# A change to a kernel

A Trainium2 kernel in Tile for eight cores. Each change is traced through the code before it is run; then its result is given, and at the end why.

## The inputs

From the reference program:

~~~python
D_MODEL = 1024
BATCH = 1
SEQ = 256
DEPTH = 2
N_A_LAYERS = DEPTH // 2
N_B_LAYERS = DEPTH - N_A_LAYERS
PLE_DIM = 256
NORM_EPS = 1e-6
GDN_HEADS = 8
GDN_HEAD_DIM = 128
GDN_KEY_DIM = GDN_HEADS * GDN_HEAD_DIM
GDN_VALUE_DIM = GDN_HEADS * GDN_HEAD_DIM
GDN_CONV = 4
GDN_CHUNK = 64
GDN_QKV_DIM = 2 * GDN_KEY_DIM + GDN_VALUE_DIM
GDN_IN_DIM = GDN_QKV_DIM + GDN_VALUE_DIM + 2 * GDN_HEADS
SB_Q_HEADS = 16
SB_KV_HEADS = 4
SB_GROUP = SB_Q_HEADS // SB_KV_HEADS
SB_HEAD_DIM = 64
SB_BLOCK = 128
MOE_GROUPS = 4
MOE_EXPERTS_PER_GROUP = 8
MOE_N_EXPERTS = MOE_GROUPS * MOE_EXPERTS_PER_GROUP
MOE_TOP_K = 2
MOE_D_EXPERT = 256
kernel_name = "yoco_gdn_stickbreak_hmoe"
~~~

The reference program's inputs, by name, type and shape, before any split over the cores:

~~~text
x: bfloat16 [1, 256, 1024]
p: bfloat16 [2, 1, 256, 256]
attn_norm: bfloat16 [2, 1024]
moe_norm: bfloat16 [2, 1024]
ple_norm: bfloat16 [2, 1024]
gdn_w_in: bfloat16 [1, 1024, 4112]
gdn_conv: bfloat16 [1, 4, 3072]
gdn_a_log: bfloat16 [1, 8]
gdn_dt_bias: bfloat16 [1, 8]
gdn_o_norm: bfloat16 [1, 128]
gdn_w_out: bfloat16 [1, 1024, 1024]
kv_norm: bfloat16 [1024]
w_kv: bfloat16 [1024, 512]
sb_w_q: bfloat16 [1, 1024, 1024]
sb_w_out: bfloat16 [1, 1024, 1024]
moe_w_group: bfloat16 [2, 1024, 4]
moe_b_group: bfloat16 [2, 4]
moe_w_expert: bfloat16 [2, 1024, 32]
moe_b_expert: bfloat16 [2, 32]
moe_w_gate: bfloat16 [2, 4, 8, 1024, 256]
moe_w_up: bfloat16 [2, 4, 8, 1024, 256]
moe_w_down: bfloat16 [2, 4, 8, 256, 1024]
ple_w_gate: bfloat16 [2, 1024, 1024]
ple_w_proj: bfloat16 [2, 256, 1024]
final_norm: bfloat16 [1024]
~~~

## The kernel

This version passes the check below. Parts that the changes do not touch are left out, as marked.

~~~python
import math
import concourse.bass as bass
from concourse import mybir
from concourse.masks import make_identity
BF = mybir.dt.bfloat16
HF = mybir.dt.float16
F32 = mybir.dt.float32
I32 = mybir.dt.int32
AF = mybir.ActivationFunctionType
OP = mybir.AluOpType
AX = mybir.AxisListType
ET = mybir.EngineType
# ... lines 13 to 37 left out
def kernel(tc, ins, outs):
    nc = tc.nc
    V, S, G, T, SY = nc.vector, nc.scalar, nc.gpsimd, nc.tensor, nc.sync
    out = outs[0]
    with (
        tc.sbuf_pool(name="w", bufs=1) as W,
        tc.sbuf_pool(name="a", bufs=1) as A,
        tc.psum_pool(name="ps", bufs=6) as PS,
        tc.manual_schedule(),
    ):
# ... lines 48 to 50 left out
        def bank(dt=F32):
            n = 512 if dt == F32 else 1024
            return PS.tile([128, n], dt, name="bank", tag="bank", bufs=6)
# ... lines 54 to 61 left out
        S.dma_start(out=sm1[:], in_=ins["attn_norm"][0].rearrange("(k p) -> k p", p=128))
        w_in = D.tile([128, 4, 8, 128], BF, name="w_in")
        w_ab16 = D.tile([128, 8, 16], BF, name="w_ab16")
        S.dma_start(out=w_ab16[:], in_=wiv[:, :, 4096:4112])
        sc2 = D.tile([128, 2], BF, name="sc2")
        S.dma_start(out=sc2[:, 0:1], in_=ins["gdn_a_log"][0:1, :].broadcast_to([128, 1]))
        S.dma_start(out=sc2[:, 1:2], in_=ins["gdn_dt_bias"][0:1, :].broadcast_to([128, 1]))
# ... lines 69 to 171 left out
        V.tensor_copy(out=idb[:], in_=idf[:])
        idh = A.tile([128, 128], HF, name="idh")
        V.tensor_copy(out=idh[:], in_=idf[:])
# ... lines 175 to 192 left out
        def select(dst, src, cmp, fill, cm, step, base=0):
            G.affine_select(
                out=dst,
# ... lines 196 to 232 left out
        V.tensor_scalar(out=m_lo2[:], in0=m_lo[:], scalar1=NEG, scalar2=None, op0=OP.add)
        def evac(i, out_, in_):
            if i % 2 == 0:
                S.copy(out=out_, in_=in_)
            else:
                V.tensor_copy(out=out_, in_=in_)
        def dummy(n, w=512, dst=None):
            p = bank() if dst is None else dst
            for _ in range(n):
                T.matmul(p[:, 0:w], lhsT=warm[:, 0:128], rhs=warm[:, 0:w], start=True, stop=True)
# ... lines 243 to 252 left out
        dummy(5)
# ... lines 254 to 264 left out
        S.activation(out=junk[:, 1], in_=x_sb[:, 1, :], func=AF.Square, accum_out=ss0[:, 1:2])
        psx = [bank(BF) for _ in range(4)]
        where = {0: (0, 0), 1: (0, 1), 2: (1, 0), 3: (1, 1), 4: (2, 0), 5: (2, 1), 6: (3, 0), 7: (3, 1)}
        ps = bank(BF)
        T.transpose(ps[:, 0:8], sm1[:], idb[0:8, 0:8])
        g0 = D.tile([128, 8], F32, name="g0")
        V.tensor_copy(out=g0[:], in_=ps[:, 0:8])
# ... lines 272 to 280 left out
        def x_out(k):
# ... lines 282 to 285 left out
            else:
                S.activation(out=xT[:, k, :], in_=src, func=AF.Copy, scale=g0[:, k : k + 1])
        for k in (0, 1, 4, 2):
            x_out(k)
        V.tensor_scalar(out=ms0[:], in0=ss0[:], scalar1=1.0 / 1024, scalar2=EPS, op0=OP.mult, op1=OP.add)
# ... lines 291 to 294 left out
        V.tensor_copy(out=scf[:], in_=sc2[:])
        dummy(2)
# ... lines 297 to 322 left out
        ps = bank(BF)
        T.transpose(ps[:, 0:12], smc[:], idb[0:12, 0:12])
# ... lines 325 to 327 left out
        S.activation(out=nea[:], in_=scf[:, 0:1], func=AF.Exp)
        S.copy(out=rrow0[:], in_=prr[:, 0:256])
# ... lines 330 to 332 left out
        V.tensor_tensor(out=u[:, 0, :].unsqueeze(2), in0=pabv[:, :, bass.ds(pid_v, 1)], in1=rc, op=OP.mult)
# ... lines 334 to 341 left out
        V.tensor_scalar(out=u[:, 0, :], in0=u[:, 0, :], scalar1=scf[:, 1:2], scalar2=None, op0=OP.add)
        V.tensor_scalar(out=u[:, 1, :], in0=u[:, 1, :], scalar1=80.0, scalar2=None, op0=OP.min)
        V.tensor_copy(out=gc[:], in_=ps[:, 0:12])
        au = D.tile([128, 2], F32, name="au")
        S.activation(out=au[:], in_=u[:, 0, :], func=AF.Abs)
        S.activation(out=au[:], in_=au[:], func=AF.Exp, scale=-1.0)
        lu = D.tile([128, 2], F32, name="lu")
        S.activation(out=lu[:], in_=au[:], func=AF.Ln, bias=onest[:], scale=1.0)
        S.preload_act_table_set("exp_and_others")
        bi = D.tile([128, 2], F32, name="bi")
        S.activation(out=bi[:], in_=u[:, 1, :], func=AF.Exp)
# ... lines 353 to 364 left out
        def silu_th(p, name):
            th = D.tile([128, 256], F32, name=name + "_th")
            S.activation(out=th[:], in_=p[:, 0:256], func=AF.Tanh, scale=0.5)
# ... lines 368 to 376 left out
        V.scalar_tensor_tensor(out=sp[:], in0=u[:, 0, :], scalar=0.0, in1=lu[:], op0=OP.max, op1=OP.add)
        gst = D.tile([128, 2], F32, name="gst")
        V.tensor_scalar(out=gst[:], in0=sp[:], scalar1=nea[:], scalar2=-1.0, op0=OP.mult, op1=OP.mult)
# ... lines 380 to 388 left out
        dummy(1)
# ... lines 390 to 392 left out
        V.tensor_copy(out=cols[:, 0, :], in_=pg[:, 0:2])
        V.tensor_scalar(out=cols[:, 1, :], in0=pg[:, 0:2], scalar1=-1.0, scalar2=None, op0=OP.mult)
        S.activation(out=ksq[:], in_=k2[:], func=AF.Square)
        V.tensor_scalar(out=bi[:], in0=bi[:], scalar1=-1.0, scalar2=-1.0, op0=OP.mult, op1=OP.add)
        def rowmat(dst, cs, masks):
            if masks is not None:
                T.matmul(dst, lhsT=idh[:], rhs=masks, start=True, stop=False)
            for i, c in enumerate(cs):
                T.matmul(
                    dst[:, i * 128 : i * 128 + 128],
# ... lines 403 to 430 left out
        V.tensor_scalar(out=kn[:], in0=psk[:, 0:2], scalar1=4 * EPS, scalar2=None, op0=OP.add)
        V.reciprocal(out=s2[:], in_=s2[:])
# ... lines 433 to 469 left out
        S.activation(out=e_out[:, 0:128], in_=pe_o[:, 0:128], func=AF.Exp, bias=cols[:, 0, 0:1])
        S.activation(out=e_out[:, 128:384], in_=pe_o[:, 128:384], func=AF.Exp, bias=cols[:, 0, 1:2])
        rs = D.tile([128, 2], F32, name="rs")
        V.scalar_tensor_tensor(out=rs[:], in0=kq[:], scalar=-0.5, in1=s2[:], op0=OP.mult, op1=OP.mult)
# ... lines 474 to 498 left out
        def l_out(dst, i):
            b = int(i > 0)
            V.scalar_tensor_tensor(
                out=dst, in0=pgi[i], scalar=s2[:, b : b + 1], in1=eo[i], op0=OP.mult, op1=OP.mult
# ... lines 503 to 517 left out
        for a in range(2):
            S.activation(
                out=pvr[:, a * 128 : a * 128 + 128],
                in_=pv[:, a * 128 : a * 128 + 128],
                func=AF.Copy,
                scale=rs[:, a : a + 1],
# ... lines 524 to 538 left out
        for b in range(2):
            T.matmul(p1[b][:, 0:128], lhsT=idh[:], rhs=B8[:, b, 1, :], start=True, stop=False)
            T.matmul(p1[b][:, 0:128], lhsT=B8[:, b, 0, :], rhs=B8[:, b, 1, :], start=False, stop=True)
            S.copy(out=TT[:, b], in_=p1[b][:, 0:128])
# ... lines 543 to 548 left out
        py = bank()
# ... lines 550 to 558 left out
        S.copy(out=Y1[:], in_=py[:, 0:384])
# ... lines 560 to 575 left out
        S.activation(out=ea[:, 0:256], in_=pe_a[:, 0:256], func=AF.Exp, bias=cols[:, 1, 0:1])
        S.activation(out=ea[:, 256:384], in_=pe_a[:, 256:384], func=AF.Exp, bias=cols[:, 1, 1:2])
        p1 = [bank() for _ in range(2)]
        py = bank()
# ... lines 580 to 588 left out
        S.copy(out=Y2[:], in_=py[:, 0:384])
        z_half(0)
        r0h = D.tile([128, 2], F32, name="r0h")
        V.tensor_scalar(out=r0h[:], in0=rstd0[:], scalar1=0.5, scalar2=None, op0=OP.mult)
        ms4 = D.tile([128, 2], F32, name="ms4")
        V.tensor_scalar(out=ms4[:], in0=ms0[:], scalar1=4.0, scalar2=None, op0=OP.mult)
# ... lines 595 to 598 left out
        py = bank()
# ... lines 600 to 602 left out
        V.tensor_copy(out=E4[:].rearrange("p b c -> p (b c)"), in_=p1[:, 0:256])
        zth = D.tile([128, 256], F32, name="zth")
        for a in range(2):
            sl = slice(a * 128, a * 128 + 128)
            S.activation(out=zth[:, sl], in_=pz_[:, sl], func=AF.Tanh, scale=r0h[:, a : a + 1])
        apply(py, [E2[:, b, 1] for b in range(2)], Y2)
        S.copy(out=Y3[:], in_=py[:, 0:384])
# ... lines 610 to 613 left out
        S.activation(out=qsq[:], in_=q2[:], func=AF.Square, scale=math.sqrt(128 * EPS))
        at = D.tile([128, 384], HF, name="at")
        V.tensor_tensor(out=at[:], in0=pgq[:, 0:384], in1=ea[:], op=OP.mult)
# ... lines 617 to 619 left out
        py = bank()
        apply(py, [E4[:, b] for b in range(2)], Y3)
        V.tensor_copy(out=X[:], in_=py[:, 0:384])
        V.scalar_tensor_tensor(out=zg[:], in0=zth[:], scalar=1.0, in1=pz_[:, 0:256], op0=OP.add, op1=OP.mult)
# ... lines 624 to 636 left out
        V.tensor_copy(out=MT[:], in_=pm[:, 0:128])
# ... lines 638 to 643 left out
        on = D.tile([128, 256], HF, name="on")
        o_pay = [A.tile([128, 128], HF, name=f"o_pay{a}") for a in range(2)]
        pot = [bank(HF) for _ in range(2)]
        def out_sq(a):
            S.activation(
# ... lines 649 to 651 left out
                scale=math.sqrt(1.0 / 128),
                accum_out=so[:, a : a + 1],
            )
            S.activation(
                out=ro[:, a : a + 1], in_=so[:, a : a + 1], func=AF.Ln, scale=ms4[:, a : a + 1], bias=qe[:, a : a + 1]
            )
            S.activation(out=ro[:, a : a + 1], in_=ro[:, a : a + 1], func=AF.Exp, scale=-0.5)
        onf = D.tile([128, 1], F32, name="onf")
        V.tensor_copy(out=onf[:], in_=onc[:])
        out_sq(0)
        out_sq(1)
        dummy(4)
        for a in range(2):
# ... lines 665 to 669 left out
            if a == 0:
                S.activation(out=o_pay[a][:], in_=pot[a][:, 0:128], func=AF.Copy, scale=onf[:])
# ... lines 672 to 674 left out
        V.tensor_copy(out=x_c[:], in_=x_sb[:, :, bass.ds(pid_v * 128, 128)])
        gd_pool.__exit__(None, None, None)
        late_pool = tc.sbuf_pool(name="late", bufs=1)
        L = late_pool.__enter__()
# ... lines 679 to 684 left out
        def open_link(dsts):
            cm = tc.collective(replica_groups=GROUPS, shared_outs=[whole(d) for d in dsts], sems=len(dsts))
            cc = cm.__enter__()
            link.append((cm, cc))
# ... lines 689 to 692 left out
        def exchange(moves):
            cc = link[0][1]
            incs = []
            for d, s_, kind, pat in moves:
                sem = links[id(d)]
                incs.append(
# ... lines 699 to 706 left out
        def alltoall(dst, src):
            exchange([(dst, src, "rearrange", "R p S f -> S p R f")])
# ... lines 709 to 718 left out
        def share_h(accs, gain, name, kfac, loads, during):
# ... lines 720 to 742 left out
            allgather([m for a in range(2) for m in ((hT[a], pay[a], ROWS), (sT[a], spay[a], SAME))])
            gate((pay[1] if name == "m1" else sq)[0:1, 0:2].bitcast(F32))
            loads()
            hl = A.tile([128, 2, 256], HF, name=name + "hl", tag="hl", bufs=2)
            for a in range(2):
                sl = slice(a * 128, a * 128 + 128)
                S.copy(out=hl[:, 0, sl], in_=accs[a][:, 0:128])
                V.tensor_tensor(out=hl[:, 1, sl], in0=accs[a][:, 0:128], in1=hl[:, 0, sl], op=OP.subtract)
            during(hl)
            r = []
            for a in range(2):
                ss = A.tile([128, 1], F32, name=f"{name}ss{a}", tag=f"sh_ss{a}", bufs=2)
                V.tensor_reduce(out=ss[:], in_=sT[a][:].rearrange("p r t -> p t r"), axis=AX.X, op=OP.add)
                r.append(A.tile([128, 1], F32, name=f"{name}r{a}", tag=f"sh_r{a}", bufs=2))
                G.tensor_tensor(out=r[a][:], in0=ss[:], in1=mhalf[:, 0:1], op=OP.pow)
            return hT, hl, r
        def residual(accs, hl, which=(0, 1)):
            for a in which:
                for i in range(2):
                    T.matmul(
                        accs[a][:, 0:128],
                        lhsT=idh[:],
                        rhs=hl[:, i, a * 128 : a * 128 + 128],
                        start=i == 0,
                        stop=False,
                    )
        esel = A.tile([32, 32, SLOTS], HF, name="esel")
        gk8 = A.tile([128, 8], BF, name="gk8")
        smT = A.tile([128, 4], F32, name="smT")
        slot = A.tile([128, 1], F32, name="slot")
        b_row = A.tile([128, 2, 36], F32, name="b_row")
        w_q2 = W.tile([128, 8, 128], HF, name="w_q2")
        w_k2 = W.tile([128, 8, 2, 64], HF, name="w_k2")
        w_v2 = W.tile([128, 8, 64], HF, name="w_v2")
        def prep():
            ps = bank(BF)
            T.transpose(ps[:, 0:4], sm2[:], idb[0:4, 0:4])
            ps2 = bank()
            T.matmul(
                ps2[:, 0:72], lhsT=ones_b[0:1, :], rhs=b_r[:].rearrange("p l n -> p (l n)"), start=True, stop=True
            )
            V.tensor_copy(out=smT[:], in_=ps[:, 0:4])
            V.tensor_copy(out=b_row[:].rearrange("p l n -> p (l n)"), in_=ps2[:, 0:72])
            merge_router(0)
            S.copy(out=esel[:], in_=idh[0:32, 0:32].unsqueeze(2).broadcast_to([32, 32, SLOTS]))
            V.scalar_tensor_tensor(
                out=u_rank[:], in0=idh[:], scalar=-SHIFT, in1=u_strict[:], op0=OP.mult, op1=OP.add
            )
            V.tensor_scalar(out=gk8[:], in0=gk[:, 0], scalar1=0.125, scalar2=None, op0=OP.mult)
            slot_i = L.tile([128, 1], I32, name="slot_i")
            G.iota(slot_i[:], [[0, 1]], base=0, channel_multiplier=1)
            V.tensor_scalar(out=slot_i[:], in0=slot_i[:], scalar1=SLOTS - 1, scalar2=None, op0=OP.bitwise_and)
            V.tensor_copy(out=slot[:], in_=slot_i[:])
            V.tensor_scalar(out=slot[:], in0=slot[:], scalar1=-SHIFT, scalar2=None, op0=OP.add)
            dummy(6)
        def fold_q():
            G.tensor_tensor(
                out=w_q2[:], in0=w_q[:], in1=gk8[:].unsqueeze(2).broadcast_to([128, 8, 128]), op=OP.mult
            )
        def fold_k():
            for i in range(2):
                G.tensor_tensor(
                    out=w_k2[:, :, i, :],
                    in0=w_kv[:, :, 0, :],
                    in1=gk[:, 1, :].unsqueeze(2).broadcast_to([128, 8, 64]),
                    op=OP.mult,
                )
        def fold_v():
            V.tensor_tensor(
                out=w_v2[:],
                in0=w_kv[:, :, 1, :],
                in1=gk[:, 1, :].unsqueeze(2).broadcast_to([128, 8, 64]),
                op=OP.mult,
            )
        def embed(l):
            ps = bank(BF)
            for kk in range(2):
                for a in range(2):
                    T.transpose(
                        ps[:, kk * 256 + a * 128 : kk * 256 + a * 128 + 128],
# ... lines 823 to 831 stand in the diff
                    T.matmul(
                        pe[:, a * 128 : a * 128 + 128],
                        lhsT=pT[:, kk, a * 128 : a * 128 + 128],
                        rhs=w_pp[l][:, kk, :],
                        start=kk == 0,
                        stop=kk == 1,
                    )
        def moe(acc, l):
# ... lines 840 to 848 stand in the diff
                    load_d(0, (1,))
                    load_ple(0)
                    load_kv(1)
                    load_gu1(10)
                else:
# ... lines 854 to 859 stand in the diff
            gm = tl([128, 2], F32, "gm")
            d = tl([128, 2, 4], F32, "d")
            em = tl([128, 2, 4, 8], F32, "em")
            mx = tl([128, 2, 8], F32, "mx")
            for a in range(2):
                for k in range(8):
                    T.matmul(pr[a][:, 0:36], lhsT=hT[a][:, k, 0:128], rhs=wr[l][:, k, :], start=k == 0, stop=k == 7)
                ps = bank(HF)
                for k in range(8):
                    T.transpose(ps[:, k * 128 : k * 128 + 128], hT[a][:, k, 0:128], idh[:])
                S.activation(
                    out=h_tok[:, a].rearrange("p k d -> p (k d)"), in_=ps[:, 0:1024], func=AF.Copy, scale=rstd[a][:]
                )
            def logits(a):
                V.scalar_tensor_tensor(
                    out=lg[:, a, :],
                    in0=pr[a][:, 0:36],
                    scalar=rstd[a][:],
                    in1=b_row[:, l, :],
                    op0=OP.mult,
                    op1=OP.add,
                )
            def group_max(a):
                V.tensor_reduce(out=gm[:, a : a + 1], in_=lg[:, a, 0:4], axis=AX.X, op=OP.max)
            def group_gap(a):
                V.tensor_scalar(
                    out=d[:, a, :], in0=lg[:, a, 0:4], scalar1=gm[:, a : a + 1], scalar2=None, op0=OP.subtract
                )
            def in_group(a):
                V.scalar_tensor_tensor(
                    out=em[:, a],
                    in0=d[:, a].unsqueeze(2).broadcast_to([128, 4, 8]),
                    scalar=1e30,
                    in1=lg[:, a, 4:36].rearrange("p (g e) -> p g e", e=8),
                    op0=OP.mult,
                    op1=OP.add,
                )
            def top(a):
                V.max(out=mx[:, a, :], in_=em[:, a].rearrange("p g e -> p (g e)"))
            for step, a in (
                (logits, 0),
                (group_max, 0),
                (group_gap, 0),
                (logits, 1),
                (in_group, 0),
                (group_max, 1),
                (top, 0),
                (group_gap, 1),
                (in_group, 1),
# ... lines 909 to 915 stand in the diff
            pp = bank()
            dummy(1)
            T.matmul(pp[:, 0:64], lhsT=u_rank[:], rhs=sel[:].rearrange("p a j -> p (a j)"), start=True, stop=False)
            T.matmul(pp[:, 32:64], lhsT=ones_h[:], rhs=sel[:, 0, :], start=False, stop=True)
            ppt = bank()
            for a in range(2):
                T.matmul(
                    ppt[0:32, a * 128 : a * 128 + 128], lhsT=sel[:, a, :], rhs=u_rank[:], start=True, stop=a == 0
                )
# ... lines 925 to 930 stand in the diff
                out=P[:].rearrange("p (a j) s -> p a j s", a=2),
                in0=pp[:, 0:64]
                .rearrange("p (a j) -> p a j", a=2)[:, :, mine]
                .unsqueeze(3)
                .broadcast_to([128, 2, 4, SLOTS]),
                in1=iota_s[:].rearrange("p (a j) s -> p a j s", a=2),
                op=OP.is_equal,
            )
            OH = [tl([128, 2, 256], HF, f"OH{i}") for i in range(4)]
            def spread(b_, i):
                for r in (2 * i, 2 * i + 1):
                    T.matmul(
                        b_[:, (r % 2) * 256 : (r % 2) * 256 + 256],
                        lhsT=esel[:, 4 * r : 4 * r + 4, :].rearrange("p e s -> p (e s)"),
                        rhs=rank[:],
                        start=True,
                        stop=True,
                    )
            def one_hot(i):
                src = ph[i][:, 0:512] if staged[i] is None else staged[i][:]
                V.tensor_scalar(
                    out=OH[i][:].rearrange("p r t -> p (r t)"), in0=src, scalar1=slot[:], scalar2=None, op0=OP.is_equal
                )
            staged = [None] * 4
            def stage(i):
                staged[i] = tl([128, 512], HF, f"st{i}")
                S.copy(out=staged[i][:], in_=ph[i][:, 0:512])
            pgx = [bank() for _ in range(4)]
            xg = tl([128, 8, 128], HF, "xg")
            if l == 0:
                fold_q()
                fold_k()
            for q in range(4):
                for kk in range(2):
                    k = q * 2 + kk
                    for a in range(2):
                        T.matmul(
                            pgx[q][:, kk * 128 : kk * 128 + 128],
                            lhsT=h_tok[:, a, k, :],
                            rhs=P[:, a * 4 : a * 4 + 4, :].rearrange("p j s -> p (j s)"),
                            start=a == 0,
                            stop=a == 1,
                        )
                evac(q + 1, xg[:, q * 2 : q * 2 + 2, :].rearrange("p k s -> p (k s)"), pgx[q][:, 0:256])
            pc = bank()
            T.matmul(pc[0:1, 0:32], lhsT=ones_h[:, 0:1], rhs=sel[:, 0, :], start=True, stop=False)
            T.matmul(pc[0:1, 0:32], lhsT=ones_h[:, 0:1], rhs=sel[:, 1, :], start=False, stop=True)
            pgu = [bank() for _ in range(2)]
            for f in range(2):
                for k in range(8):
                    for j in range(4):
                        T.matmul(
                            pgu[f][32 * j : 32 * j + 32, 0:256],
                            lhsT=xg[:, k, 32 * j : 32 * j + 32],
                            rhs=w_gu[l][:, j, k, :, f * 128 : f * 128 + 128],
                            start=k == 0,
                            stop=k == 7,
                            tile_position=(0, 32 * j),
                        )
            dl = tl([128, 2, 5], F32, "dl")
            V.tensor_tensor(
                out=dl[:, :, 0:4], in0=emf[:, :, mine], in1=mx[:, :, 0:1].broadcast_to([128, 2, 4]), op=OP.subtract
            )
            V.tensor_tensor(out=dl[:, :, 4:5], in0=mx[:, :, 1:2], in1=mx[:, :, 0:1], op=OP.subtract)
            ed = tl([128, 2, 5], F32, "ed")
            S.activation(out=ed[:], in_=dl[:], func=AF.Exp)
            eg = tl([128, 2, 4], F32, "eg")
            S.activation(out=eg[:], in_=d[:], func=AF.Exp)
            cnt = tl([1, 1], F32, "cnt")
            V.tensor_reduce(out=cnt[:], in_=pc[0:1, 0:32], axis=AX.X, op=OP.max)
            cnti = tl([1, 1], I32, "cnti")
            V.tensor_copy(out=cnti[:], in_=cnt[:])
            gs = tl([128, 2], F32, "gs")
            V.tensor_reduce(out=gs[:], in_=eg[:], axis=AX.X, op=OP.add)
            wf = tl([128, 2], F32, "wf")
            V.scalar_tensor_tensor(out=wf[:], in0=ed[:, :, 4], scalar=1.0, in1=gs[:], op0=OP.add, op1=OP.mult)
            V.reciprocal(out=wf[:], in_=wf[:])
            wl = tl([128, 2, 4], F32, "wl")
            V.scalar_tensor_tensor(
                out=wl[:], in0=ed[:, :, 0:4], scalar=0.5, in1=sel[:, :, mine], op0=OP.mult, op1=OP.mult
            )
            wh = tl([128, 2, 4], HF, "wh")
            V.tensor_tensor(out=wh[:], in0=wl[:], in1=wf[:].unsqueeze(2).broadcast_to([128, 2, 4]), op=OP.mult)
            th = tl([128, 2, 128], F32, "th")
            hh = tl([128, 2, 128], HF, "hh")
            hhT = tl([128, 2, 128], HF, "hhT")
            ws = tl([128, 1], F32, "ws")
            pws = bank()
            pst = [bank(HF) for _ in range(2)]
            for f in range(2):
                S.activation(out=th[:, f], in_=pgu[f][:, 0:128], func=AF.Tanh, scale=0.5)
                V.scalar_tensor_tensor(
                    out=th[:, f], in0=th[:, f], scalar=1.0, in1=pgu[f][:, 0:128], op0=OP.add, op1=OP.mult
                )
                if f == 1:
                    for j in range(4):
                        for a in range(2):
                            T.matmul(
                                pws[32 * j : 32 * j + 32, 0:1],
                                lhsT=P[:, a * 4 + j, :],
                                rhs=wh[:, a, j : j + 1],
                                start=a == 0,
# ... lines 1033 to 1039 stand in the diff
            ph = accs_bank()
            for i in range(2):
                spread(ph[i], i)
            T.transpose(pst[1][:, 0:128], hh[:, 1], idh[:])
            S.copy(out=ws[:], in_=pws[:, 0:1])
            stage(0)
            stage(1)
            V.tensor_copy(out=hhT[:, 1], in_=pst[1][:, 0:128])
            yg = [tl([128, 8, 64], HF, f"yg{i}") for i in range(2)]
            py = [bank() for _ in range(4)]
            for f in range(2):
                for q in range(4):
                    h, g = divmod(q, 2)
                    for j in range(4):
                        T.matmul(
                            py[q][32 * j : 32 * j + 32, 0:256].rearrange("p (s c) -> p s c", c=64),
                            lhsT=hhT[:, f, 32 * j : 32 * j + 32],
                            rhs=w_d[l][:, j, f].rearrange("p (s c) -> p s c", c=128)[
                                :, 4 * g : 4 * g + 4, 64 * h : 64 * h + 64
                            ],
                            start=f == 0,
                            stop=f == 1,
                            tile_position=(0, 32 * j),
# ... lines 1063 to 1072 stand in the diff
                iota_r = tl([128, 8, SLOTS], F32, "iota_r")
                V.tensor_copy(out=iota_r[:], in_=iota_s[:])
                slot_r = tl([128, 1], F32, "slot_r")
                V.tensor_copy(out=slot_r[:], in_=slot[:])
                nri = tl([1, 1], I32, "nri")
                V.tensor_scalar(out=nri[:], in0=cnti[:], scalar1=SLOTS - 1, scalar2=None, op0=OP.add)
                V.tensor_scalar(out=nri[:], in0=nri[:], scalar1=5, scalar2=None, op0=OP.arith_shift_right)
                pos = tl([128, 64], F32, "pos")
                pf = acc_bank()
                T.matmul(pf[:, 0:64], lhsT=u_rank[:], rhs=sel[:].rearrange("p a j -> p (a j)"), start=True, stop=False)
                T.matmul(pf[:, 32:64], lhsT=ones_h[:], rhs=sel[:, 0, :], start=False, stop=True)
                V.tensor_copy(out=pos[:], in_=pf[:, 0:64])
                Pr = tl([128, 8, SLOTS], HF, "Pr")
                xr = tl([128, 8, 128], HF, "xr")
                tr = tl([128, 2, 128], F32, "tr")
                hr = tl([128, 2, 128], HF, "hr")
                hrT = tl([128, 2, 128], HF, "hrT")
                wsr = tl([128, 1], F32, "wsr")
                yr = tl([128, 8, 128], HF, "yr")
                YR_ = tl([128, 8, 128], HF, "YR_")
                OHr = tl([128, 8, 256], HF, "OHr")
                nr = nc.values_load(nri[0:1, 0:1], min_val=1, max_val=8)
                with tc.For_i(1, nr, 1):
                    V.tensor_scalar(out=iota_r[:], in0=iota_r[:], scalar1=float(SLOTS), scalar2=None, op0=OP.add)
                    V.tensor_scalar(out=slot_r[:], in0=slot_r[:], scalar1=float(SLOTS), scalar2=None, op0=OP.add)
                    V.tensor_tensor(
                        out=Pr[:].rearrange("p (a j) s -> p a j s", a=2),
                        in0=pos[:]
                        .rearrange("p (a j) -> p a j", a=2)[:, :, mine]
                        .unsqueeze(3)
                        .broadcast_to([128, 2, 4, SLOTS]),
                        in1=iota_r[:].rearrange("p (a j) s -> p a j s", a=2),
                        op=OP.is_equal,
                    )
                    for q in range(4):
                        pf = acc_bank()
                        for kk in range(2):
                            k = q * 2 + kk
                            for a in range(2):
                                T.matmul(
                                    pf[:, kk * 128 : kk * 128 + 128],
                                    lhsT=h_tok[:, a, k, :],
                                    rhs=Pr[:, a * 4 : a * 4 + 4, :].rearrange("p j s -> p (j s)"),
                                    start=a == 0,
                                    stop=a == 1,
                                )
                        evac(q, xr[:, q * 2 : q * 2 + 2, :].rearrange("p k s -> p (k s)"), pf[:, 0:256])
                    for f in range(2):
                        pf = acc_bank()
                        for k in range(8):
                            for j in range(4):
                                T.matmul(
                                    pf[32 * j : 32 * j + 32, 0:256],
                                    lhsT=xr[:, k, 32 * j : 32 * j + 32],
                                    rhs=w_gu[l][:, j, k, :, f * 128 : f * 128 + 128],
                                    start=k == 0,
                                    stop=k == 7,
                                    tile_position=(0, 32 * j),
                                )
                        S.activation(out=tr[:, f], in_=pf[:, 0:128], func=AF.Tanh, scale=0.5)
                        V.scalar_tensor_tensor(
                            out=tr[:, f], in0=tr[:, f], scalar=1.0, in1=pf[:, 0:128], op0=OP.add, op1=OP.mult
                        )
                        V.tensor_tensor(out=hr[:, f], in0=pf[:, 128:256], in1=tr[:, f], op=OP.mult)
                    pf = acc_bank()
                    for f in range(2):
                        T.matmul(pf[:, f * 128 : f * 128 + 128], lhsT=hr[:, f], rhs=idh[:], start=True, stop=True)
                    V.tensor_copy(out=hrT[:].rearrange("p f s -> p (f s)"), in_=pf[:, 0:256])
                    pf = acc_bank()
                    for j in range(4):
                        for a in range(2):
                            T.matmul(
                                pf[32 * j : 32 * j + 32, 0:1],
                                lhsT=Pr[:, a * 4 + j, :],
                                rhs=wh[:, a, j : j + 1],
                                start=a == 0,
                                stop=a == 1,
                                tile_position=(0, 32 * j),
                            )
                    V.tensor_copy(out=wsr[:], in_=pf[:, 0:1])
                    for q in range(4):
                        pf = acc_bank()
                        for f in range(2):
                            for j in range(4):
                                T.matmul(
                                    pf[32 * j : 32 * j + 32, 0:256],
                                    lhsT=hrT[:, f, 32 * j : 32 * j + 32],
                                    rhs=w_d[l][:, j, f, q * 256 : q * 256 + 256],
                                    start=f == 0,
                                    stop=f == 1,
                                    tile_position=(0, 32 * j),
                                )
                        V.tensor_scalar(
                            out=yr[:, q * 2 : q * 2 + 2, :].rearrange("p k d -> p (k d)"),
                            in0=pf[:, 0:256],
                            scalar1=wsr[:],
                            scalar2=None,
                            op0=OP.mult,
                        )
                    open_link([YR_])
                    alltoall(YR_, yr)
                    close_link()
                    for i in range(4):
                        pf = acc_bank()
                        spread(pf, i)
                        V.tensor_scalar(
                            out=OHr[:, 2 * i : 2 * i + 2, :].rearrange("p r t -> p (r t)"),
                            in0=pf[:, 0:512],
                            scalar1=slot_r[:],
                            scalar2=None,
                            op0=OP.is_equal,
                        )
                    pa = accs_bank()
                    residual(pa, hl)
                    for a in range(2):
                        for r in range(8):
                            T.matmul(
                                pa[a][:, 0:128],
                                lhsT=YR_[:, r, :],
                                rhs=OHr[:, r, a * 128 : a * 128 + 128],
                                start=False,
                                stop=r == 7,
                            )
                    for a in range(2):
# ... lines 1197 to 1204 stand in the diff
            YAh = [YA[:, :, 0:64], YA[:, :, 64:128]]
            open_link(YAh + (share_bufs("p0", "at") + o2_all + share_bufs("m1") if l == 0 else share_bufs("p1") + f_all + f_sT))
            for q in range(4):
                h, g = divmod(q, 2)
                dst = yg[h][:, 4 * g : 4 * g + 4, :].rearrange("p s c -> p (s c)")
                if q % 2 == 0:
                    S.activation(out=dst, in_=py[q][:, 0:256], func=AF.Copy, scale=ws[:])
                else:
# ... lines 1213 to 1220 stand in the diff
                load_gu1(4)
            else:
                load_ple(1)
                SY.dma_start(out=fn_b[:], in_=ins["final_norm"].rearrange("(o n) -> o n", o=1).broadcast_to([128, 128]))
            for i in range(4):
                one_hot(i)
            for a in range(2):
                for r in range(8):
                    T.matmul(
                        acc2[a][:, 0:128],
                        lhsT=YA[:, r, :],
                        rhs=OH[r // 2][:, r % 2, a * 128 : a * 128 + 128],
                        start=False,
                        stop=r == 7,
                    )
            return acc2, e
        o2_all = [L.tile([128, 8, 128], HF, name=f"o2_all{a}") for a in range(2)]
        f_all = [L.tile([128, 8, 128], HF, name=f"f_all{a}") for a in range(2)]
        f_sT = [L.tile([128, 8, 1], F32, name=f"f_sT{a}") for a in range(2)]
        open_link(o_all + share_bufs("m0"))
        allgather([(o_all[a], o_pay[a], ROWS) for a in range(2)])
        gate(o_pay[0][0:1, 0:2].bitcast(F32))
        SY.dma_start(out=w_q[:], in_=rows(ins["sb_w_q"][0]))
        load_kv(0)
        load_router(1)
        prep()
        acc = accs_bank()
        for a in range(2):
            T.matmul(acc[a][:, 0:128], lhsT=x_c[:, a, :], rhs=idb[:], start=True, stop=False)
        for a in range(2):
            for k in range(8):
                T.matmul(acc[a][:, 0:128], lhsT=w_go[:, k, :], rhs=o_all[a][:, k, :], start=False, stop=k == 7)
            dummy(1, 128)
        acc, e = moe(acc, 0)
        def ple_gate(acc, l, e, middle):
            nm_ = f"p{l}"
            def loads():
                if l == 0:
                    SY.dma_start(out=w_so[:], in_=rows(ins["sb_w_out"][0]))
                    load_gu1(9)
            hT, hl, rh = share_h(acc, smT[:, 2 + l : 3 + l], nm_, 4.0, loads, lambda hl: dummy(2))
            th = L.tile([128, 256], HF, name=nm_ + "th", tag="pth")
            m = L.tile([128, 256], HF, name=nm_ + "m", tag="pm")
            pg_ = [bank() for _ in range(2)]
            def z_th(a):
                for k in range(8):
                    T.matmul(
                        pg_[a][:, 0:128], lhsT=hT[a][:, k, 0:128], rhs=w_pg[l][:, k, :], start=k == 0, stop=k == 7
                    )
                sl = slice(a * 128, a * 128 + 128)
                S.activation(out=th[:, sl], in_=pg_[a][:, 0:128], func=AF.Tanh, scale=rh[a][:])
            def half(a):
                sl = slice(a * 128, a * 128 + 128)
                V.tensor_tensor(out=m[:, sl], in0=th[:, sl], in1=e[:, sl], op=OP.mult)
            z_th(0)
            middle(hl)
            z_th(1)
            return m, hl, half
        nxt = []
        def ple0_middle(hl):
            nxt.append(accs_bank())
            residual(nxt[0], hl)
            for a in range(2):
                T.matmul(nxt[0][a][:, 0:128], lhsT=e[:, a * 128 : a * 128 + 128], rhs=idh[:], start=False, stop=False)
            fold_v()
        m, hl, half = ple_gate(acc, 0, e, ple0_middle)
        acc = nxt.pop()
        for a in range(2):
            half(a)
            if a == 1:
                dummy(1)
            T.matmul(acc[a][:, 0:128], lhsT=m[:, a * 128 : a * 128 + 128], rhs=idh[:], start=False, stop=True)
        def at_during(hl):
            S.preload_act_table_set("natural_log_exp_and_others")
            merge_router(1)
            for i in range(2):
                T.matmul(pz[i][:, 0:384], lhsT=idh[:], rhs=m3_up[:], start=True, stop=False)
            dummy(2)
        def at_loads():
            load_gu1(36)
# ... lines 1301 to 1305 left out
        rr = L.tile([128, 256], F32, name="rr")
        kq_ = L.tile([128, 2, 256], HF, name="kqT")
        kT, qT = kq_[:, 0], kq_[:, 1]
        vt = L.tile([128, 2, 64], HF, name="vt")
# ... lines 1310 to 1313 left out
        def drain(a):
            sl = slice(a * 128, a * 128 + 128)
            S.copy(out=rr[:, sl], in_=prr[a][:, 0:128])
# ... lines 1317 to 1343 left out
        for a in range(2):
            S.activation(out=vt[:, a, :], in_=pv_[:, a * 64 : a * 64 + 64], func=AF.Copy, scale=rstd[a][:])
# ... lines 1346 to 1349 left out
        for i in range(2):
            ph = hp[i]
            T.matmul(pz[i][:, 0:256], lhsT=kT[ph, 0:128], rhs=qT[ph, :], start=False, stop=False)
            T.matmul(pz[i][:, 256:384], lhsT=kT[ph, 128:256], rhs=qT[ph, 128:256], start=False, stop=True)
        for i in range(2):
            ph = hp[i]
            T.matmul(pr_[0][i][:, 0:128], lhsT=kT[ph, 0:128], rhs=qT[ph, 0:128], start=False, stop=False)
        for i in range(2):
            ph = hp[i]
            d_ = pr_[1][i]
            T.matmul(d_[:, 0:256], lhsT=idh[:], rhs=m3_up[:, 128:384], start=True, stop=False)
            T.matmul(d_[:, 0:128], lhsT=kT[ph, 0:128], rhs=qT[ph, 128:256], start=False, stop=False)
            T.matmul(d_[:, 128:256], lhsT=kT[ph, 128:256], rhs=qT[ph, 128:256], start=False, stop=False)
        po_ = accs_bank()
        dummy(4, dst=po_[1])
        zc = [L.tile([128, 256], F32, name=f"zc{i}") for i in range(3)]
        spz = [L.tile([128, 256], HF, name=f"spz{i}") for i in range(3)]
        atn = [L.tile([128, 256], HF, name=f"atn{i}") for i in range(3)]
        o2_pay = [L.tile([128, 128], HF, name=f"o2_pay{a}") for a in range(2)]
# ... lines 1369 to 1372 left out
        def clip(u_):
            for i, src, dst in parts[u_]:
                V.tensor_scalar(out=zc[u_][:, dst], in0=pz[i][:, src], scalar1=60.0, scalar2=None, op0=OP.min)
        def expz(u_):
            S.activation(out=zc[u_][:], in_=zc[u_][:], func=AF.Exp)
        def log1p(u_):
            S.activation(out=zc[u_][:], in_=zc[u_][:], func=AF.Ln, bias=1.0, scale=1.0)
        def logits_of(u_):
            for i, src, dst in parts[u_]:
                V.tensor_tensor(out=spz[u_][:, dst], in0=pz[i][:, src], in1=zc[u_][:, dst], op=OP.max)
                p = pr_[int(u_ > 0)][i]
                n = 256 if u_ else 128
                T.matmul(p[:, 0:n], lhsT=nl_incl[:], rhs=spz[u_][:, dst], start=False, stop=u_ == 0)
                if u_:
                    T.matmul(p[:, 0:128], lhsT=negones_h[:], rhs=spz[u_][:, 128:256], start=False, stop=True)
        def weights(u_):
            for i, src, dst in parts[u_]:
                n = 256 if u_ else 128
                S.activation(out=atn[u_][:, dst], in_=pr_[int(u_ > 0)][i][:, 0:n], func=AF.Exp)
# ... lines 1392 to 1411 left out
        V.tensor_copy(out=o2_pay[0][:], in_=po_[0][:, 0:128])
# ... lines 1413 to 1423 left out
        V.tensor_copy(out=o2_pay[1][:], in_=po_[1][:, 0:128])
        allgather([(o2_all[a], o2_pay[a], ROWS) for a in range(2)])
        acc = accs_bank()
        dummy(1)
        for a in range(2):
            residual(acc, hl, (a,))
            if a == 0:
                dummy(1)
            for k in range(8):
                T.matmul(acc[a][:, 0:128], lhsT=w_so[:, k, :], rhs=o2_all[a][:, k, :], start=False, stop=k == 7)
            if a == 0:
                dummy(3)
        acc, e = moe(acc, 1)
        uu = L.tile([128, 256], F32, name="uu")
        pt = []
        def ple1_middle(hl):
            pt.append(bank())
# ... lines 1441 to 1446 left out
        h6 = L.tile([128, 256], F32, name="h6")
        f_pay = [L.tile([128, 128], HF, name=f"f_pay{a}") for a in range(2)]
        f_sp = [L.tile([128, 1], F32, name=f"f_sp{a}") for a in range(2)]
        sqf = L.tile([128, 256], BF, name="sqf")
        ssp = L.tile([128, 2], F32, name="ssp")
# ... lines 1452 to 1482 left out
        rf = L.tile([128, 2], F32, name="rf")
        fo = [L.tile([128, 8, 128], BF, name=f"fo{a}") for a in range(2)]
        def f_scale(a):
# ... lines 1486 to 1489 left out
            else:
                S.activation(out=r_, in_=r_, func=AF.Ln)
                S.activation(out=r_, in_=r_, func=AF.Exp, scale=-0.5)
        def f_write(a, lo, hi, on_act):
            src = f_all[a][:, lo:hi, :]
            dst = fo[a][:, lo:hi, :]
            r_ = rf[:, a : a + 1]
            if on_act:
                S.activation(out=dst, in_=src, func=AF.Copy, scale=r_)
            else:
                V.tensor_scalar(out=dst, in0=src, scalar1=r_, scalar2=None, op0=OP.mult)
            (S if on_act else SY).dma_start(
                out=out[0, a * 128 : a * 128 + 128, lo * 128 : hi * 128], in_=dst.rearrange("p r d -> p (r d)")
# ... lines 1503 to 1510 left out
~~~

## The check

Each version is built for the chip and then run in the instruction-level simulator with its race detector on. The run must end, and the outputs must be finite and agree with the reference within bounds. A version can fail by a data race, a semaphore race, a deadlock, NaN or inf, wrong values, a read of memory that it has not written, or a refusal by the build. The simulator fills memory that was never written with NaN and refuses most reads of bytes that still belong to an earlier tile. Tile gives a tile its slot at its first write; tiles of one tag take their slots in the order in which the code first writes them, while other ready work may be reordered; a deadlock over slots is found when the kernel is built. The race detector takes semaphore waits and drains, with what follows from them, as order. Queue order serves between TensorE's matmuls and transposes, except in the row-tile case below; on another engine it does not order a compute instruction's write after an earlier compute instruction's read, whatever the distance. It also counts as data races, when nothing orders them, two engines on one PSUM bank and 32-partition quadrant, reads included; two matmuls from different row tiles of one tiling mode into one bank and quadrant; and two Pool instructions in which different Q7 cores both read or both write the same 16 partitions, the cores being counted from each operand's start partition. A wait on an engine's compute instruction covers its earlier compute instructions. Most reads of SBUF or PSUM bytes last written under another tensor's name are refused, padding included.

## Change 1, to the kernel above

~~~diff
--- before.py
+++ after.py
@@ -823,9 +823,7 @@
                         p_sb[:, l, a, kk * 128 : kk * 128 + 128],
                         idb[:],
                     )
-            pT = L.tile([128, 2, 256], HF, name=f"pT{l}", tag="pT")
-            S.copy(out=pT[:].rearrange("p k t -> p (k t)"), in_=ps[:, 0:512])
-            return pT
+            return ps
         def embed_out(pT, l, pe):
             for a in range(2):
                 for kk in range(2):
@@ -840,9 +838,11 @@
             nm_ = f"m{l}"
             def tl(shape, dt, n, bufs=1):
                 return L.tile(shape, dt, name=nm_ + n, tag="mp_" + n, bufs=bufs)
+            pps = []
             def during(hl):
                 S.preload_act_table_set("exp_and_others")
-                dummy(4)
+                pps.append(embed(l))
+                dummy(3)
             def loads():
                 if l == 0:
                     load_d(0, (0,))
@@ -854,6 +854,8 @@
                     load_gu1(64 - gu1_next[0])
                     load_d(1, (0, 1))
             hT, hl, rstd = share_h(acc, smT[:, l : l + 1], nm_, 1.0, loads, during)
+            pT = L.tile([128, 2, 256], HF, name=f"pT{l}", tag="pT")
+            V.tensor_copy(out=pT[:].rearrange("p k t -> p (k t)"), in_=pps[0][:, 0:512])
             pr = [bank() for _ in range(2)]
             h_tok = tl([128, 2, 8, 128], HF, "tok")
             lg = tl([128, 2, 36], F32, "lg")
@@ -909,7 +911,9 @@
                 (top, 1),
             ):
                 step(a)
-            dummy(3)
+            pe = bank()
+            embed_out(pT, l, pe)
+            dummy(2)
             emf = em[:].rearrange("p a g e -> p a (g e)")
             sel = tl([128, 2, 32], HF, "sel")
             V.tensor_tensor(out=sel[:], in0=emf, in1=mx[:, :, 1:2].broadcast_to([128, 2, 32]), op=OP.is_ge)
@@ -925,6 +929,8 @@
             T.matmul(ppt[0:32, 128:256], lhsT=sel[:, 0, :], rhs=ones_h[:], start=False, stop=True)
             rank = tl([32, 256], HF, "rank")
             S.copy(out=rank[:], in_=ppt[0:32, 0:256])
+            e = L.tile([128, 256], HF, name=f"emb{l}", tag="emb")
+            S.activation(out=e[:], in_=pe[:, 0:256], func=AF.Copy, scale=0.5)
             mine = bass.ds(pid_v * 4, 4)
             P = tl([128, 8, SLOTS], HF, "P")
             V.tensor_tensor(
@@ -1033,7 +1039,6 @@
                                 stop=a == 1,
                                 tile_position=(0, 32 * j),
                             )
-                    pT = embed(l)
                     T.transpose(pst[0][:, 0:128], hh[:, 0], idh[:])
                     V.tensor_copy(out=hhT[:, 0], in_=pst[0][:, 0:128])
                 V.tensor_tensor(out=hh[:, f], in0=pgu[f][:, 128:256], in1=th[:, f], op=OP.mult)
@@ -1063,10 +1068,10 @@
                         )
             ph.append(bank())
             spread(ph[2], 2)
-            pe = bank()
+            ph.append(bank())
+            spread(ph[3], 3)
             if l == 0:
-                dummy(2, dst=pe)
-            embed_out(pT, l, pe)
+                dummy(2)
             cv = nc.values_load(cnti[0:1, 0:1], min_val=0, max_val=256)
             close_link()
             with tc.If(cv > SLOTS):
@@ -1197,8 +1202,6 @@
                         sl = slice(a * 128, a * 128 + 128)
                         V.tensor_copy(out=hl[:, 0, sl], in_=pa[a][:, 0:128])
                         V.tensor_tensor(out=hl[:, 1, sl], in0=pa[a][:, 0:128], in1=hl[:, 0, sl], op=OP.subtract)
-            ph.append(bank())
-            spread(ph[3], 3)
             acc2 = accs_bank()
             residual(acc2, hl)
             YA = tl([128, 8, 128], HF, "YA")
@@ -1213,8 +1216,6 @@
                     V.tensor_scalar(out=dst, in0=py[q][:, 0:256], scalar1=ws[:], scalar2=None, op0=OP.mult)
                     alltoall(YAh[h], yg[h])
             stage(2)
-            e = L.tile([128, 256], HF, name=f"emb{l}", tag="emb")
-            S.activation(out=e[:], in_=pe[:, 0:256], func=AF.Copy, scale=0.5)
             gate(yg[0][0:1, 7, 62:64].bitcast(F32))
             if l == 0:
                 load_p(1)
~~~

### Trace

1. Hunks, in order.
   - `embed`: the `pT` tile and its `S.copy` go; it returns the PSUM tile `ps` (tag "bank").
   - `during` in `moe`: `pps.append(embed(l))`, and `dummy(4)` becomes `dummy(3)`.
   - After `share_h`: `pT` (SBUF, [128, 2, 256] HF, tag "pT") is filled by `V.tensor_copy` from `pps[0]`.
   - After the top-2 steps: `pe = bank()`, `embed_out(pT, l, pe)`, and `dummy(3)` becomes `dummy(2)`.
   - After `rank`: `e` (tag "emb") is filled from `pe` by ScalarE.
   - In the f == 1 block: `pT = embed(l)` goes.
   - Before the If: `ph.append(bank())`, `spread(ph[3], 3)`; `dummy(2, dst=pe)` becomes `dummy(2)` for l == 0; `embed_out` goes.
   - After the If: the old `ph[3]` allocation and spread go, and the old `e` write goes.

2. `embed` in its new place. The transposes write columns 0 to 511 of a BF tile of 1024 columns: kk*256 + a*128 + 128 gives 128, 256, 384, 512. That covers what `pps[0][:, 0:512]` reads. The source `p_sb[:, l, ...]` is filled by loads that are partly left out. For l = 1, `load_p(1)` is issued in the tail of `moe(acc, 0)`, ahead of `moe(acc, 1)`. For l = 0 the call that fills it is not printed; no load printed between the new and old positions would make the old one the first legal place. Tile carries the DMA wait. Nothing is found here.

3. The VectorE copy. Its source is one PSUM tensor of BF elements, its destination SBUF HF. The Trainium skill lets VectorE read any dtype from PSUM at an element-aligned address. It fills all 512 elements per partition of `pT` before `embed_out` reads `pT[:, kk, a*128 : a*128+128]`. There is one slot for tag "pT"; the l = 0 tile is last read in `moe(acc, 0)`, well before l = 1 writes. Closed.

4. `embed_out` early. It needs `w_pp[l]`. Is there a load of it between the new and the old position? The printed lines from `share_h` to the old position contain no load call: `loads()` runs inside `share_h`, ahead of both positions, and `load_ple(1)` comes after both. So the move passes over no load. Each column half of `pe` is a group with start at kk = 0 and stop at kk = 1, a = 0 finishing before a = 1 opens, so clearing bits over the bank harms nothing: the finished half keeps its data.

5. `e` early. `S.activation(out=e[:], in_=pe[:, 0:256], ..., scale=0.5)` reads exactly the 256 columns written. It follows `rank` on ScalarE and depends on no later work. The tag "emb" at l = 1 waits only for reads of the l = 0 `e`, in the first `ple_gate` and `ple0_middle`, both earlier. The function still returns `acc2, e` with the same name in scope. Closed.

6. Now the six "bank" slots: `PS.tile(..., tag="bank", bufs=6)`. First writes in code order for a trip of `moe`, numbered from the embed tile:
   - 1 embed `ps`; 2 dummy(3); 3 `pr[0]`; 4 `ps` HF for a = 0; 5 `pr[1]`; 6 `ps` HF for a = 1.
   - 7 `pe`: wants one slot out of 1 to 6. Tile 1 is read by the VectorE copy that stands earlier, so a slot comes free.
   - 8 dummy(2); 9 `pp`; 10 dummy(1); 11 `ppt`; 12 to 15 `pgx`; 16 `pc`; 17, 18 `pgu`; 19 `pws`; 20 `pst[0]`; 21 `pst[1]`; 22 to 25 `py`; 26 `ph[2]`; 27 `ph[3]`; 28 the dummy for l == 0.

   `ph[0]` and `ph[1]` come from `accs_bank()`, whose definition is left out; the list then grows by `bank()`.

7. Middle tiles. Does `pe` held across `pp`, `ppt` block anything? At `ppt` (11) the live ones can be `pe`, `pp`, the dummy and itself: under six. At `pgx[1]` (13), the slot of `pe` is freed by the `e` activation, which is earlier in code than the first `pgx` evacuation. `pgx[3]` needs `pp` free: the VectorE compare into `P` reads it, before any `pgx` matmul. `py[0]` (22) can take the slot of `pc`, read by `V.tensor_reduce(out=cnt...)` earlier. `py[1]`, `py[2]` follow reads of `pgu`; `py[3]` follows `S.copy(out=ws[:], ...)`. `ph[2]` follows the copy of `pst[0]`, `ph[3]` the copy of `pst[1]`. All these reads stand earlier in the code. So through tile 27 the count closes, with exactly six live.

8. Tile 28, at l == 0. `dummy(2)` has no `dst`, so `p = bank() if dst is None else dst` makes a new tile, and its first matmul needs a seventh slot. Who is live there?
   - `py[0]` to `py[3]`: last read in `S.activation(out=dst, in_=py[q][:, 0:256], ...)` and `V.tensor_scalar(out=dst, in0=py[q]...)`, after the `tc.If`.
   - `ph[2]`: last read in `stage(2)`, after the If.
   - `ph[3]`: last read in `one_hot(3)`, since `staged[3]` stays None; after the If.

   Six slots, six tiles, and each release lies behind `with tc.If(cv > SLOTS):`.

9. Could the scheduler let other work go ahead and place the dummy later? The old code did ask for a seventh tile, `ph[3]`, while `py`, `ph[2]` and `pe` were live. That request stood after the If, in the same stretch as the `py` evacuations, so those evacuations could be issued first, and a slot came free. Here the request stands before `close_link()` and the If, while the reads that free a slot stand behind it. The If is scheduled as a discrete unit which contains TensorE work of its own (`T.matmul(pf[:, 0:64], ...)`, and the remainder loop). For the dummy to get its slot, the control flow must be passed by ScalarE and VectorE first, and TensorE must pass it with the dummy outstanding. If instructions keep their side of the block, the dummy waits on a release that cannot be scheduled until the dummy is done: a cycle. At run time with the If taken, TensorE stuck at the dummy would also leave the body's VectorE copies of `pf` waiting.

10. Does the rest of the code fit that reading? The removed line was `dummy(2, dst=pe)`, which wrote into an existing tile; with `py`, `ph[2]`, `pe` live the old count before the If was exactly six. The If body takes only `acc_bank()` and `accs_bank()`, never `bank()`. At l == 1 the dummy is absent and six suffice, so only the first `moe` is in question.

11. Remaining places. `spread(ph[3], 3)` before the If reads `rank` and `esel`, both written earlier; its two 256-column groups fill the 512 columns that `one_hot(3)` reads. The If body updates `hl` and not `rank`, so the value is unchanged. `acc2 = accs_bank()` still follows `stage(0)` and `stage(1)`. No race or wrong value appears.

12. Weighing: moved reads and writes are all sound, and the bank count closes through tile 27. The one fault is tile 28 at l == 0: a seventh "bank" tile before the If with all six held until after it. The one doubt is whether the scheduler may carry that dummy across the If. The forecast is a deadlock over PSUM slots, found when the kernel is built.

Verdict before the run: it deadlocks (chance of passing: 10 in 100).

### Result

The version deadlocked.

~~~text
concourse.bass_interp.DeadlockException: Deadlock detected!
Tile bank_1078 (needed by I-1079, InstMatmult from kernel.py::242) is waiting for a slot of tag 'bank' (without tag= or offset=, a tile's tag is its name) of pool 'ps' (bufs=6); all of that tag's slots are held by bank_1036, bank_1037, bank_1038, bank_1039, bank_1072, bank_1075.
If the tiles on a line above must be live at the same time, raise bufs= for their tag or give some of them another tag.
Core 0, ins I-1080, InstMatmult from kernel.py::242 deadlocked waiting for instruction I-1079, InstMatmult from kernel.py::242 to start in instruction I-1080
Core 0, ins I-1084, InstTensorLoad from kernel.py::1075 deadlocked waiting for instruction I-1080, InstMatmult from kernel.py::242 to start in instruction I-1084
Core 0, ins I-1095, BassTileConditionalBlock from kernel.py::1077 deadlocked waiting for instruction I-1084, InstTensorLoad from kernel.py::1075 to start in instruction I-1095
Core 0, ins I-1344, InstMatmult from kernel.py::762 deadlocked waiting for instruction I-1338, InstTensorCopy from kernel.py::1203 to complete in instruction I-1344
Core 0, ins I-1344, InstMatmult from kernel.py::762 deadlocked waiting for instruction I-1105, InstMatmult from kernel.py::1087 to start in instruction I-1344
Core 0, ins I-1344, InstMatmult from kernel.py::762 deadlocked waiting for instruction I-1095, BassTileConditionalBlock from kernel.py::1077 to start in instruction I-1344
Core 0, ins I-1344, InstMatmult from kernel.py::762 deadlocked waiting for instruction I-1320, InstMatmult from kernel.py::762 to start in instruction I-1344
Core 0, ins I-1345, InstMatmult from kernel.py::762 deadlocked waiting for instruction I-1339, InstTensorTensor from kernel.py::1204 to complete in instruction I-1345
Core 0, ins I-1345, InstMatmult from kernel.py::762 deadlocked waiting for instruction I-1105, InstMatmult from kernel.py::1087 to start in instruction I-1345
[cut]
~~~

## Trying a fix

Step 8 found it. bank_1078 is the dummy's own tile, needed by I-1079 at kernel.py::242; bank_1036 to bank_1039 are py, bank_1072 and bank_1075 are ph[2] and ph[3]. The block at ::1077 waits behind it. The dummy needs an existing tile whose contents are not yet wanted.

~~~diff
--- before.py
+++ after.py
@@ -1070,7 +1070,7 @@
             spread(ph[2], 2)
             ph.append(bank())
+            if l == 0:
+                dummy(2, dst=ph[3])
             spread(ph[3], 3)
-            if l == 0:
-                dummy(2)
             cv = nc.values_load(cnti[0:1, 0:1], min_val=0, max_val=256)
             close_link()
~~~

The dummy now writes ph[3] before its spread, so exactly six bank tiles are live before the If and no release behind it is needed. The two spread matmuls start new groups over all 512 columns, so no dummy value survives. Queue order covers these TensorE writes, although the spread contracts over only 32 rows after a 128-row matmul. What remains is a fault in the moved embed work, hidden because the build stopped first. Chance of passing: 86 in 100.

The patched version passed the check.

The run confirms that a dummy written into `ph[3]` breaks the slot cycle. It found no fault in the moved embed work, so the sentence above that names one as remaining is not borne out. The patched version was not run on a chip. The patch cures the fault and keeps the moves of the embed work and of `spread(ph[3], 3)`. It gives up the dummy's own tile, writing into an existing one as the old line did, and the dummy's place after the spread: both dummy matmuls now stand ahead of `spread(ph[3], 3)`. The printed lines show no other place to mend.

## Why change 1 failed

Two things decide the case. A tile takes its slot at its first write, tiles of one tag in code order. By the message, the TensorE load at ::1075 waits for the dummy's second matmul, and the block at ::1077 waits for that load. So the dummy's slot must not depend on a read after the block. Before the change, `dummy(2, dst=pe)` borrowed a tile that `embed_out` then overwrote, and `ph[3]` was allocated only after the If, beside the `py` evacuations.

On a chip. The build stops while the instructions are being ordered, so no program exists and nothing reaches a chip.

The trace in hindsight. Step 8 decided it, and its count holds. Step 9 left open whether the scheduler could carry the dummy past the block; the chain of waits in the message shows that it did not. Step 7's closing count, "with exactly six live", holds at tile 27, and step 10's "six suffice" at l == 1 is borne out by the patched version, which passed. Step 6 leaned on `accs_bank()`, whose definition is left out; the holders in the message fit its reading that those tiles take no "bank" slot. Step 6 is false in one place: `pp = bank()` stands before `dummy(1)`, but the dummy's matmul is written before the first matmul into `pp`, so by first writes the dummy is tile 9 and `pp` is tile 10. Step 7's "`pgx[3]` needs `pp` free" inherits that slip: counted six tiles back in the corrected order, it is `pc`, tile 16, that needs the release of `pp`. That read also stands earlier, so neither the count at tile 27 nor the verdict changes.

To carry over. When a change gives a tile of a bounded tag its first write ahead of a conditional block that waits for that write, the tiles of that tag written earlier whose last uses stand in the block or are ordered after it, as `tc.manual_schedule()` orders them here, must leave it a slot. The tile that a warm-up helper takes when called without a destination needs a slot too.
